# A change to a kernel

A Trainium2 kernel in raw Bass. Each change is traced through the code before it is run; then its result is given, and at the end why.

## The inputs

From the reference program:

~~~python
D_MODEL = 2048
BATCH = 1
SEQ = 256
DEPTH = 1
N_MIXERS = 3
EPS = 1e-6
GLA_HEADS = 4
GLA_DK = D_MODEL // 2
GLA_DV = D_MODEL
GLA_HK = GLA_DK // GLA_HEADS
GLA_HV = GLA_DV // GLA_HEADS
GLA_RANK = 16
GLA_TAU = 16.0
GLA_CHUNK = 64
GLA_IN = 2 * GLA_DK + 2 * GLA_DV + GLA_RANK
POOL_WINDOWS = (2, 4, 8, 16)
POOL_GROUPS = 4
POOL_GW = D_MODEL // POOL_GROUPS
DIFF_HEADS = 8
DIFF_HD = D_MODEL // DIFF_HEADS // 2
DIFF_VD = 2 * DIFF_HD
Q_BLOCK = 128
REL_BUCKETS = 32
REL_MAX_DIST = 128
FFN_HIDDEN = ((8 * D_MODEL + 3 * 256 - 1) // (3 * 256)) * 256
N_GLA = (DEPTH + 2) // N_MIXERS
N_POOL = (DEPTH + 1) // N_MIXERS
N_DIFF = DEPTH // N_MIXERS
D_HEAD = 128
NSA_HEADS = 8
NSA_KV_GROUPS = 2
NSA_Q_PER_KV = NSA_HEADS // NSA_KV_GROUPS
SB_HEADS = 8
MIX_WIDTH = (NSA_HEADS + SB_HEADS) * D_HEAD
NSA_KV_WIDTH = NSA_KV_GROUPS * D_HEAD
IN_WIDTHS = (NSA_HEADS * D_HEAD,) + (NSA_KV_WIDTH,) * 6 + (NSA_HEADS * 3,) + (SB_HEADS * D_HEAD,) * 3
IN_COLS = sum(IN_WIDTHS)
def setup_inputs(seed=0):
    out = dict(first_inputs(seed))
    for name, value in second_inputs(seed + 1).items():
        if name != "x":
            out[name + "_2"] = value
    return out
def setup_inputs(seed=0):
    import zlib
    import numpy as np
    out = dict(_drawn_inputs(seed))
    spreads = {}
    factors = {'gla_b_a': 3.096,
     'gla_g_norm': 5.999,
     't5_table_2': 3.016,
     'norm_mix_2': 5.576,
     'cmp_pos_k_2': 8.0,
     'cmp_pos_v_2': 8.0,
     'norm_mem_q_2': 8.0,
     'norm_mem_kv_2': 8.0,
     'norm_ffn_2': 58.432,
     'norm_final_2': 7.708}
    for name, (base, spread) in spreads.items():
        noise = np.random.default_rng([zlib.crc32(name.encode()), seed]).standard_normal(out[name].shape)
        drawn = base * np.exp(spread * noise) if base else spread * noise
        out[name] = __import__('jax').numpy.asarray(drawn.astype(out[name].dtype))
    for name, factor in factors.items():
        out[name] = (out[name] * factor).astype(out[name].dtype)
    return out
~~~

## The kernel

This version passes the check below. Parts that the changes do not touch are left out, as marked.

~~~python
import math
from contextlib import ExitStack
import numpy as np
import concourse.bass as bass
from concourse import mybir
P = 128
D = 2048
KD = D // P
TOK = 256
TT = TOK // P
GLA_H, GLA_DK, GLA_DV, GLA_RANK = 4, D // 2, D, 16
FFN = ((8 * D + 3 * 256 - 1) // (3 * 256)) * 256
NSA_H, NSA_G, SB_H, DH = 8, 2, 8, 128
NSA_R = NSA_H // NSA_G
CMP_LEN, CMP_STRIDE = 32, 16
N_CMP = (TOK - CMP_LEN) // CMP_STRIDE + 1
BUCKETS, MAX_DIST = 32, 128
MEM_H, N_MEM = 4, 256
PEER_H, PEER_K, PEER_KEYS = 8, 16, 128
PEER_E = PEER_H * PEER_K
NEG = -1e30
EPS = 1e-6
ATT_SCALE = DH ** -0.5
GLA_SCALE = (GLA_DK // GLA_H) ** -0.5
LEVELS = [64, 32, 16, 8, 4, 2, 1]
SB_START, SB_END = 16512, 229368
CH = 512
TILE = 2048
RING = 4
UNIT = TILE // 2
UNITS = 4
ROWS = 8
CHOICES = [(0, 0, 2), (0, 2, 5), (0, 5, 8), (1, 0, 3), (1, 3, 6), (1, 6, 8)]
DOT_ROUNDS = [[(0, 1, 1), (1, 3, 2), (3, 5, 3), (5, 7, 4), (7, 8, None)], [(0, 1, 5), (1, 8, None)]]
FREE = ROWS + 1
T_GLA_IN = 0
T_GLA_OUT = T_GLA_IN + 48
T_GU = T_GLA_OUT + 16
N_GU = 2 * FFN // CH
T_DOWN = T_GU + 4 * N_GU
N_DOWN = FFN // P
T_IN2 = T_DOWN + N_DOWN
T_CMP = T_IN2 + 44
T_OUT2 = T_CMP + 4
T_MEM = T_OUT2 + 16
T_MEMO = T_MEM + 12
T_PQ = T_MEMO + 4
N_TILES = T_PQ + 16
C_ID, C_ONE = 0, 128
C_AFTER = 256
C_SB = C_AFTER + 128
C_CV = C_SB + 384
C_I16 = C_CV + 32
N_KEPT = C_I16 + 16
C_DIAG = N_KEPT
C_LVL = C_DIAG + 128
C_OH = C_LVL + 128 * len(LEVELS)
N_CONST = C_OH + 512
W_G0, W_G1, W_GMIX, W_GMQ, W_GMKV, W_GFFN = 0, 16, 32, 48, 64, 80
W_BA, W_GN = 96, 104
W_GATE = 112
W_POS = W_GATE + 384
W_W2 = W_POS + 64
W_TAB = W_W2 + 256
W_KEPT = W_TAB + 8
W_ALR = W_KEPT
W_A2 = W_ALR + 256
N_PAR = W_A2 + 1024
# ... lines 69 to 93 left out
def gelu(ch, V, ALU, dve, sem, x, tmp, poly, tanh):
    ch.link(V.tensor_tensor(tmp, x, x, ALU.mult))
    ch.link(V.tensor_scalar(tmp, tmp, 0.044715, 1.0, ALU.mult, ALU.add))
    ch.mark(V.tensor_tensor(tmp, tmp, x, ALU.mult), poly)
    dve.wait_ge(sem(tanh), 1)
# ... lines 99 to 112 left out
def hybrid_block(nc, stream, par, consts, xT, memT, subk, gfin_row, u_tab, v_tab, bias_scratch, bias_rows, out, upto=99):
    f32, u32 = mybir.dt.float32, mybir.dt.uint32
    ALU = mybir.AluOpType
    ACT = mybir.ActivationFunctionType
    X = mybir.AxisListType.X
    with ExitStack() as ctx:
        def sb(name, shape, dt=f32):
            return ctx.enter_context(nc.sbuf_tensor(name, shape, dt))
        sems = {}
        def sem(name):
            if name not in sems:
                sems[name] = ctx.enter_context(nc.semaphore(name))
            return sems[name]
        f32r = mybir.dt.float32r
        at = SB_START
        def place(name, shape, dt=f32, at=at):
            return nc.alloc_sbuf_tensor_at(name, shape, dt, offset=at), at + 4 * int(np.prod(shape[1:]))
        rows, _ = place("rows", [P, ROWS, D])
        ring, at = place("ring", [P, RING, TILE], at=at)
        WH, at = place("WH", [P, UNITS, UNIT], f32r, at)
        WL, at = place("WL", [P, UNITS, UNIT], f32r, at)
        XT, at = place("XT", [P, KD, TOK], at=at)
        XR, _ = place("XR", [P, TT, D], at=at)
        HH, at = place("HH", [P, KD, TOK], f32r, at)
# ... lines 137 to 140 left out
        ps = ctx.enter_context(nc.psum_tensor("ps", [P, 8, 512], f32))
        N_ARENA = (SB_END - at) // 4
        ARENA_AT = at
        arena, _ = place("arena", [P, N_ARENA], at=at)
        def split_views(name, at, tiles):
            h, b = place(name + "_h", [P, tiles, TOK], f32r, ARENA_AT + 4 * at)
            l, b = place(name + "_l", [P, tiles, TOK], f32r, b)
            return h, l, (b - ARENA_AT) // 4
        def take(at, *shape, parts=P):
            n = int(np.prod(shape))
            assert at + n <= N_ARENA, (at, n)
            v = arena[0:parts, at:at + n]
            names = "abcd"[:len(shape)]
            if len(shape) > 1:
                v = v.rearrange(f"p ({' '.join(names)}) -> p {' '.join(names)}",
                                **{k: s for k, s in zip(names[1:], shape[1:])})
            return v, at + n
        ident, ones = CO[:, C_ID:C_ID + P], CO[:, C_ONE:C_ONE + P]
# ... lines 159 to 163 left out
        RS = XT
        SC, a = take(a, GLA_H, 3, P)
        TMP, a = take(a, 8, P)
        AT, _ = take(a - 8 * P, TOK, parts=GLA_RANK)
        GC, a = take(a, N_CONST - N_KEPT)
        GP, a = take(a, N_PAR - W_KEPT)
        QP, KP = QPK[:, 0:8, :], QPK[:, 8:16, :]
# ... lines 171 to 177 left out
        KSW, a = take(a, 4, TOK)
        VSW, a = take(a, TT, 4, P)
        QS, a = take(a, SB_H, TOK)
        KS, a = take(a, SB_H, TOK)
        VS, a = take(a, TT, SB_H * P)
        BIAS0, a = take(a, NSA_H, P)
        BIAS1, a = take(a, NSA_H, TOK)
        BIAS = [BIAS0, BIAS1]
        BLK, _ = take(a, 2, CMP_LEN, 2 * N_CMP)
        SBZ, b = take(a, 2, 384)
        SBA, b = take(b, 2, 384)
        SBF, b = take(b, 2, 384)
        SBW, b = take(b, 2, 384)
        L, a = take(a, 2, 4, TOK)
        SQ2, _ = take(a, KD, TOK)
        PT, a = take(a, 2, 1536)
        PTC1, a = take(a, NSA_R, TOK, parts=N_CMP)
        PTC0, _ = take(NSA_H * TOK, NSA_R, TOK, parts=N_CMP)
        PTCS = [PTC0, PTC1]
        GT, a = take(a, TT, 24)
        SM, a = take(a, 512)
        VC, a = take(a, 2, P, parts=N_CMP)
        PC, a = take(a, TT, NSA_H, N_CMP)
        GE, a = take(a, 4, 4 * N_CMP)
        ML, a = take(0, KD, TOK)
        MNH, MNL, _ = split_views("MN", a, KD)
        ME, a = take(a, TT, MEM_H, N_MEM)
        MPT, a = take(a, 2, MEM_H, TOK)
        MOH, MOL, a = split_views("MO", a, MEM_H)
        a = 3 * KD * TOK
        SQ3, a = take(a, KD, TOK)
        MK, a = take(a, MEM_H, TOK)
        MV, a = take(a, TT, MEM_H * P)
        MQ, a = take(a, MEM_H, TOK)
# ... lines 212 to 217 left out
        SQ4, _ = take(a, KD, TOK)
# ... lines 219 to 231 left out
        XN = XR
        JUNK = S2.rearrange("p a b -> p (a b)")
        GROW = SS.rearrange("p a b -> p (a b)")
        FIN = HN
# ... lines 236 to 240 left out
        TI, BI, BH, IDU, STG = (v.bitcast(u32) for v in (TI, BI, BH, IDU, STG))
        full = [sem(f"weight_tile_in_slot{s}") for s in range(RING)]
        hi_done = sem("weight_units_leading_part")
        split = sem("weight_units_split")
        used = sem("weight_units_multiplied")
        pair_free = [sem(f"chunk_pair{s}_read") for s in range(2)]
        c_tanh = sem("gu_tanh_done")
        NORMS = {
# ... lines 249 to 252 left out
        ACT_SQUARES = {"norm0": [0, 1], "norm1": [0, 1, 2], "norm2": [2, 0, 1], "memn": [0, 1], "norm3": [0, 1, 2], "norm4": [0, 1, 2]}
        DVE_SQUARES = {"norm0": [2, 3], "norm1": [3], "norm2": [3], "memn": [2, 3], "norm3": [3], "norm4": [3]}
        def wait_norm(eng, step, name):
            eng.wait_ge(sem(step + "_ready"), NORMS[step].index(name) + 1)
        def wait_square(eng, name, g):
            for side, groups in (("act", ACT_SQUARES), ("dve", DVE_SQUARES)):
                if g in groups[name]:
                    before = sum(len(groups[m]) for m in NORMS["sums"][:NORMS["sums"].index(name)])
                    eng.wait_ge(sem(f"squares_{side}"), before + groups[name].index(g) + 1)
        def norm_group(name, g):
            return 4 * NORMS["sums"].index(name) + g + 1
        class Chain:
            def __init__(self, eng, name):
                self.eng, self.sem, self.n, self.off = eng, sem(name), 0, 0
            def post(self, ins):
                self.n += 1
                ins.then_inc(self.sem, 1)
            def join(self):
                self.eng.wait_ge(self.sem, self.off + self.n)
            def link(self, ins):
                self.post(ins)
                self.join()
            def mark(self, ins, name):
                self.link(ins)
                self.eng.sem_inc(sem(name), 1)
        def half_tile(t, at):
            return t[:, at % UNITS, :]
        def raw_half(u):
            return ring[:, u // 2 % RING, (u % 2) * UNIT:(u % 2 + 1) * UNIT]
        def split_hi(act, u, i=0):
            if u % 2 == 0:
                act.wait_ge(full[u // 2 % RING], 16 * (u // 2 // RING + 1) + i * 32)
            if u >= UNITS:
                act.wait_ge(used, i * 16 + (u - UNITS + 1))
                act.wait_ge(sem("params_in"), 32)
            nc.scalar.activation(half_tile(WH, u), raw_half(u), ACT.Copy).then_inc(hi_done, 1)
        def split_lo(dve, u, i=0):
            dve.wait_ge(hi_done, i * 16 + (u + 1))
            dve.wait_ge(sem("params_in"), 32)
            nc.vector.tensor_tensor(half_tile(WL, u), raw_half(u), half_tile(WH, u).bitcast(f32), ALU.subtract).then_inc(split, 1)
        class Splitter:
            def __init__(self, eng, step):
                self.eng, self.step, self.next = eng, step, 0
            def until(self, tiles):
                while self.next < min(2 * tiles + UNITS, 2 * n_all):
                    self.step(self.eng, self.next)
                    self.next += 1
# ... lines 300 to 306 left out
        def pair(c):
            return ps[:, 2 * (c % 2):2 * (c % 2) + 2, :]
        def pair_sub(c):
            return pair(c).rearrange("p b (s t) -> p (b s) t", t=TOK)
        block = ctx.enter_context(nc.Block())
        @block.sync
        def _(sp):
# ... lines 314 to 318 left out
            for s in range(RING):
                sp.dma_start(ring[:, s, :], stream[s]).then_inc(full[s], 16)
            with sp.Fori(1, n_all // RING) as i:
                for s in range(RING):
                    sp.wait_ge(split, i * (2 * RING) + 2 * (s + 1 - RING))
                    sp.dma_start(ring[:, s, :], stream[bass.ds(i * RING + s, 1)].rearrange("a p n -> (a p) n")).then_inc(full[s], 16)
            if upto < 8:
                sp.wait_ge(sem("end"), 1)
# ... lines 327 to 331 left out
        def _(pe):
            mm = nc.tensor.matmul
            def three(o, pairs, start, stop):
                for n, (l, r) in enumerate(pairs):
                    last = mm(o, l, r, start=start and n == 0, stop=stop and n == 2)
                return last
            def chunk(c, t, rhs, form, tiles=4, i=0, i_pair=0, ready=None):
                xh, xl = rhs
                pe.wait_ge(pair_free[c % 2], c // 2 + 1 + i_pair)
                for u in range(2 * t, 2 * (t + tiles)):
                    if ready and u % 2 == 0:
                        name, count = ready
                        pe.wait_ge(sem(name), count + (u // 2 - t))
                    pe.wait_ge(split, i * 16 + (u + 1))
                    wh, wl = (half_tile(w, u).rearrange("p (k n) -> p k n", k=2) for w in (WH, WL))
                    for k in range(2):
# ... lines 348 to 355 left out
                        else:
                            o = pair(c)
                            for s in range(TT):
                                h, l = xh[:, kt, s * P:(s + 1) * P], xl[:, kt, s * P:(s + 1) * P]
                                last = three(o[:, s, :], ((h, wh[:, k, :]), (h, wl[:, k, :]), (l, wh[:, k, :])),
                                             start=first, stop=end)
                    last.then_inc(used, 1)
            def chunks(c, t, count, rhs, form, ready):
                with pe.Fori(0, count // 2) as i:
                    for j in range(2):
                        chunk(c + j, t + 4 * j, rhs, form, i=i, i_pair=i, ready=ready)
            def square_sum(name, src, groups, bank=4):
                order = (ACT_SQUARES[name] + DVE_SQUARES[name])
                for g in groups:
                    wait_square(pe, name, g)
                    for k in range(4):
                        last = mm(ps[:, bank, 0:TOK], ones, src[:, 4 * g + k, :], start=g == order[0] and k == 0,
                                  stop=g == order[3] and k == 3)
                if groups[-1] == order[3]:
                    last.then_inc(sem("sums_ready"), 1)
            XX = (HH, HL)
# ... lines 377 to 451 left out
            def down(j, i=0, first=False, end=False):
                if j % 4 == 0:
                    pe.wait_ge(sem("ffn_act_split"), i * 2 + (j // 4 + 1))
                for u in range(2 * (T_DOWN + j), 2 * (T_DOWN + j) + 2):
                    pe.wait_ge(split, i * 16 + (u + 1))
                    for m in range(8):
                        s = 8 * (u % 2) + m
                        h, l = half_tile(WH, u)[:, m * P:(m + 1) * P], half_tile(WL, u)[:, m * P:(m + 1) * P]
                        xh, xl = HH[:, j % 8, :], HL[:, j % 8, :]
                        last = three(allo[:, s, :], ((h, xh), (h, xl), (l, xh)),
                                     start=first and s % 2 == 0, stop=end and s % 2 == 1)
                    last.then_inc(used, 1)
            for j in range(8):
                down(j, first=j == 0)
# ... lines 466 to 475 left out
            for tt in range(TT):
                for k in range(KD):
                    last = mm(ps[:, 4, 64 * tt:64 * tt + 24], SQ2[:, k, tt * P:(tt + 1) * P],
                              PA[:, W_GATE + 24 * k:W_GATE + 24 * k + 24], start=k == 0, stop=k == KD - 1)
            last.then_inc(sem("gate_logits"), 1)
            pe.wait_ge(sem("blocks_ready"), 1)
            for kv in range(2):
                for j in range(4):
                    u = 2 * T_CMP + 4 * kv + j
                    pe.wait_ge(split, u + 1)
                    for l in range(8):
                        for part in (WH, WL):
                            last = mm(ps[:, 5 + kv, 0:2 * N_CMP], half_tile(part, u)[:, l * P:(l + 1) * P].bitcast(f32),
                                      BLK[:, kv, 8 * j + l, :], start=j + l == 0 and part is WH, stop=j == 3 and l == 7 and part is WL)
                    last.then_inc(used, 1)
            pe.wait_ge(sem("cmp_gelu"), 1)
            mm(ps[:, 7, 0:2 * N_CMP], PA[:, W_W2:W_W2 + P], GE[:, 0, 0:2 * N_CMP], start=True, stop=True)
            for g in range(NSA_G):
                last = mm(ps[0:N_CMP, 7, P + g * P:P + (g + 1) * P], GE[:, 0, 30 + g * N_CMP:30 + (g + 1) * N_CMP],
                          PA[:, W_W2 + P:W_W2 + 2 * P], start=True, stop=True)
            last.then_inc(sem("cmp_out"), 1)
            if upto < 5:
                return
            pe.wait_ge(sem("cmp_out_read"), 1)
            pe.wait_ge(sem("gates_ready"), 1)
# ... lines 501 to 508 left out
            def nsa_logits(n):
                g, b, tt = n // 4, n // 2 % 2, n % 2
                keys = (tt + 1) * P
                if n >= 2:
                    pe.wait_ge(sem("nsa_logits_read"), n - 1)
                elif n == 1:
                    pe.wait_ge(sem("cmp_logits_read"), 2)
                for r in range(NSA_R):
                    o = ps[:, 2 + 2 * (n % 2) + r // 2, (r % 2) * TOK:(r % 2) * TOK + keys]
                    last = mm(o, QN[:, NSA_R * g + r, tt * P:(tt + 1) * P], KSW[:, 2 * b + g, 0:keys],
                              start=True, stop=True)
                last.then_inc(sem("nsa_logits"), 1)
            def nsa_transposes(n):
                tt = n % 2
                pe.wait_ge(sem("nsa_p"), n + 1)
                pe.wait_ge(sem("transposes_read"), n + 4)
                for st in range(tt + 1):
                    for r in range(NSA_R):
                        last = nc.tensor.transpose(ps[:, 6 + st, r * P:(r + 1) * P], L[:, n % 2, r, st * P:(st + 1) * P], ident)
                last.then_inc(sem("transposes"), 1)
            def cmp_transposes(g, tt):
                n = 2 * g + tt
                pe.wait_ge(sem("cmp_p"), tt + 1)
                if n >= 2:
                    pe.wait_ge(sem("transposes_read"), n - 1)
                for r in range(NSA_R):
                    last = nc.tensor.transpose(ps[0:N_CMP, 6 + n % 2, r * P:(r + 1) * P], PC[:, tt, NSA_R * g + r, :], ident)
                last.then_inc(sem("transposes"), 1)
# ... lines 537 to 541 left out
            for g in range(NSA_G):
# ... lines 543 to 550 left out
                for r in range(NSA_R):
                    o = ps[:, r // 2, (r % 2) * TOK:(r % 2 + 1) * TOK]
                    mm(o, VC[:, g, :], PTCS[g][:, r, :], start=True, stop=False)
                    for b in range(2):
                        mm(o, VSW[:, 0, 2 * b + g, :], PT[:, b, r * TOK:(r + 1) * TOK], start=False, stop=False)
                        last = mm(o[:, P:TOK], VSW[:, 1, 2 * b + g, :], PT[:, b, 1024 + r * P:1024 + (r + 1) * P],
                                  start=False, stop=b == 1)
                last.then_inc(sem("nsa_o"), 1)
            after_mask = CO[:, C_AFTER:C_AFTER + P]
            pe.wait_ge(sem("nsa_o_read"), 2)
            for n in range(SB_H // 2):
                if n == 0:
                    pe.wait_ge(sem("nsa_logits_read"), 8)
                for j in range(2):
                    h = 2 * n + j
                    o = ps[:, j, :]
                    mm(o[:, 0:TOK], KS[:, h, 0:P], QS[:, h, :], start=True, stop=True)
                    last = mm(o[:, TOK:TOK + P], KS[:, h, P:TOK], QS[:, h, P:TOK], start=True, stop=True)
                last.then_inc(sem("sb_z"), 1)
                pe.wait_ge(sem("sb_fail"), n + 1)
                for j in range(2):
                    o = ps[:, 2 + j, :]
                    mm(o[:, 0:TOK], after_mask, SBF[:, j, 0:TOK], start=True, stop=False)
                    mm(o[:, P:TOK], ones, SBF[:, j, TOK:TOK + P], start=False, stop=False)
                    last = mm(o[:, TOK:TOK + P], after_mask, SBF[:, j, TOK:TOK + P], start=False, stop=True)
                last.then_inc(sem("sb_after"), 1)
                pe.wait_ge(sem("sb_w"), n + 1)
                if n:
                    pe.wait_ge(sem("sb_o_read"), n)
                for j in range(2):
# ... lines 581 to 583 left out
                    last = mm(o[:, P:TOK], VS[:, 1, h * P:(h + 1) * P], SBW[:, j, TOK:TOK + P], start=False, stop=True)
                last.then_inc(sem("sb_o"), 1)
            pe.wait_ge(sem("sb_o_read"), 4)
            c = chunk_of["out2"]
# ... lines 588 to 632 left out
            def turn(src, n0):
                for m in range(8):
                    n = n0 + m
                    tt, k0 = m // 4, 4 * (m % 4)
                    if n >= 4:
                        pe.wait_ge(sem("turned_read"), n - 3)
                    for k in range(4):
                        last = nc.tensor.transpose(ps[:, n % 4, k * P:(k + 1) * P], src[:, k0 + k, tt * P:(tt + 1) * P], ident)
                    last.then_inc(sem("turned"), 1)
# ... lines 642 to 650 left out
        def _(pool):
# ... lines 652 to 655 left out
            pool.wait_ge(sem("bias_row_masked"), 1)
            pool.dma_start(bias_scratch, rstd[0:NSA_H, 2:4, :].rearrange("h a b -> h (a b)")).then_inc(sem("bias_stored"), 16)
            pool.wait_ge(sem("bias_stored"), 16)
            row = bass.AP(bias_scratch.tensor, 0, [[0, P], [512, NSA_H], [1, 512]])
# ... lines 660 to 686 left out
            pool.wait_ge(sem("nsa_o"), 2)
# ... lines 688 to 719 left out
        def _(act):
            ch = Chain(act, "act_chain")
            A = nc.scalar.activation
            W = Splitter(act, split_hi)
            def squares(name, src, dst, groups=None):
                for g in ACT_SQUARES[name] if groups is None else groups:
                    A(dst[:, 4 * g:4 * g + 4, :], src[:, 4 * g:4 * g + 4, :], ACT.Square).then_inc(sem("squares_act"), 1)
            def root(name, cols):
                wait_norm(act, "means", name)
                ch.mark(A(cols, cols, ACT.Sqrt), "roots_ready")
            def leading(name, src, dst):
                for g in range(4):
                    act.wait_ge(sem("norm_scaled"), 4 * norm_group(name, g))
                    A(dst[:, 4 * g:4 * g + 4, :], src[:, 4 * g:4 * g + 4, :], ACT.Copy).then_inc(sem("norm_leading"), 1)
# ... lines 734 to 753 left out
            def gla_chunk(n):
                c = 4 + n
                W.until(4 * c + 4)
                act.wait_ge(used, 8 * c + 8)
                if n < 4:
                    ch.link(A(VN[:, :, n * CH:(n + 1) * CH], pair(c), ACT.Copy))
                    act.sem_inc(pair_free[c % 2], 1)
                    act.sem_inc(sem("v_ready"), 1)
                else:
                    m = n - 4
                    ch.mark(A(RS[:, 4 * m:4 * m + 4, :], pair_sub(c), ACT.Tanh, scale=0.5), "r_tanh")
            def level_exp(n):
                act.wait_ge(sem("level_diff"), n)
                ch.mark(A(flat, flat, ACT.Exp), "level_exp")
# ... lines 768 to 780 left out
            for h in range(GLA_H):
                act.wait_ge(sem("gla_y"), h + 1)
                A(HH[:, 4 * h:4 * h + 4, :], QPK[:, 4 * h:4 * h + 4, :], ACT.Copy).then_inc(sem("gla_y_leading"), 1)
            act.dma_start(XT[:, :, :], xT).then_inc(sem("x_in"), 16)
            for n in range(4):
# ... lines 786 to 794 left out
            with act.Fori(0, N_GU // 2) as i:
                for j in range(2):
                    for u in range(2 * (T_GU + 4 * j) + UNITS, 2 * (T_GU + 4 * j + 4) + UNITS):
                        split_hi(act, u, i)
                    act.wait_ge(used, i * 16 + 2 * (T_GU + 4 * j + 4))
                    act.wait_ge(sem("gu_half"), i * 2 + (j + 1))
                    act.wait_ge(sem("params_in"), 32)
                    g = ps[:, 2 * ((c0 + j) % 2), :]
                    A(TH[:, j, :, :], g.rearrange("p (s t) -> p s t", t=TOK), ACT.Tanh, scale=0.5).then_inc(c_tanh, 1)
            act.wait_ge(c_tanh, N_GU)
            with act.Fori(0, N_DOWN // 8) as i:
# ... lines 806 to 820 left out
            for n, form in enumerate("TTTTNTTTTNN"):
                W.until(T_IN2 + 4 * n + 4)
                act.wait_ge(used, 2 * (T_IN2 + 4 * n + 4))
                ch.link(A(dst[n], pair_sub(c + n) if form == "T" else pair(c + n), ACT.Copy))
                act.sem_inc(pair_free[(c + n) % 2], 1)
                act.sem_inc(sem("in2_ready"), 1)
            act.wait_ge(sem("gate_logits"), 1)
            for tt in range(TT):
                ch.link(A(GT[:, tt, :], ps[:, 4, 64 * tt:64 * tt + 24], ACT.Tanh, scale=0.5))
            act.sem_inc(sem("gates_tanh"), 1)
            W.until(T_CMP + 4)
            act.wait_ge(sem("cmp_poly"), 1)
            ch.mark(A(GE[:, 2, :], GE[:, 2, :], ACT.Tanh, scale=math.sqrt(2 / math.pi)), "cmp_tanh")
            act.wait_ge(sem("cmp_out"), 1)
            ch.link(A(GE[:, 1, 0:2 * N_CMP], ps[:, 7, 0:2 * N_CMP], ACT.Copy))
            ch.mark(A(VC[:, :, :], ps[0:N_CMP, 7, P:3 * P].rearrange("p (a b) -> p a b", b=P), ACT.Copy), "cmp_out_read")
            if upto < 5:
                return
            for tt in range(TT):
                act.wait_ge(sem("cmp_sub"), tt + 1)
# ... lines 841 to 847 left out
            def nsa_exp(n):
                tt = n % 2
                keys = (tt + 1) * P
                act.wait_ge(sem("nsa_max"), n + 1)
                for r in range(NSA_R):
                    ch.post(A(L[:, n % 2, r, 0:keys], L[:, n % 2, r, 0:keys], ACT.Exp, bias=SM[:, 8 * (n % 2) + r:8 * (n % 2) + r + 1],
                              accum_out=SM[:, 16 + 8 * (n % 2) + r:16 + 8 * (n % 2) + r + 1]))
                ch.join()
                act.sem_inc(sem("nsa_exp"), 1)
            def nsa_pt(n):
                g, b, tt = n // 4, n // 2 % 2, n % 2
                act.wait_ge(sem("transposes"), 4 + n + 1)
                if n == 4:
                    act.wait_ge(sem("nsa_o"), 1)
                ch.post(A(PT[:, b, 0:1024].rearrange("p (r t) -> p r t", t=TOK)[:, :, tt * P:(tt + 1) * P],
                          ps[:, 6, :].rearrange("p (r t) -> p r t", t=P), ACT.Copy))
                if tt:
                    ch.post(A(PT[:, b, 1024:1536], ps[:, 7, :], ACT.Copy))
                ch.join()
                act.sem_inc(sem("transposes_read"), 1)
            def nsa_o(g):
                act.wait_ge(sem("nsa_o"), g + 1)
                A(HH[:, 4 * g:4 * g + 4, :], ps[:, 0:2, :].rearrange("p b (s t) -> p (b s) t", t=TOK), ACT.Copy).then_inc(sem("attention_leading"), 1)
            nsa_exp(0)
            for n in range(8):
                if n + 1 < 8:
                    nsa_exp(n + 1)
                nsa_pt(n)
                if n == 4:
                    nsa_o(0)
            nsa_o(1)
            for n in range(SB_H // 2):
                act.wait_ge(sem("sb_z"), n + 1)
                ch.mark(A(SBZ, ps[:, 0:2, 0:384], ACT.Copy, scale=ATT_SCALE), "sb_z_read")
                act.wait_ge(sem("sb_abs"), n + 1)
                ch.link(A(SBA, SBA, ACT.Exp, scale=-1.0))
                ch.mark(A(SBA, SBA, ACT.Ln, bias=1.0), "sb_ln")
                act.wait_ge(sem("sb_arg"), n + 1)
                ch.mark(A(SBW, SBW, ACT.Exp), "sb_exp")
                act.wait_ge(sem("sb_o"), n + 1)
                A(HH[:, 8 + 2 * n:10 + 2 * n, :], ps[:, 4, :].rearrange("p (s t) -> p s t", t=TOK), ACT.Copy).then_inc(sem("attention_leading"), 1)
            if upto < 5:
                return
            act.wait_ge(sem("mem_in"), 16)
            squares("memn", ML, SQ3)
            W.until(T_OUT2 + 4)
            root("memn", rstd[:, 1, :])
            leading("memn", SQ3, MNH)
            W.until(T_OUT2 + 12)
            act.wait_ge(sem("norm_split"), norm_group("memn", 3))
# ... lines 898 to 905 left out
            for n, (d, form, name) in enumerate(((MK, "T", "mem_qk_ready"), (MV, "N", "mem_v_ready"), (MQ, "T", "mem_qk_ready"))):
                W.until(T_MEM + 4 * n + 4)
                act.wait_ge(used, 2 * (T_MEM + 4 * n + 4))
                ch.mark(A(d, pair_sub(c + n) if form == "T" else pair(c + n), ACT.Copy), name)
                act.sem_inc(pair_free[(c + n) % 2], 1)
# ... lines 911 to 927 left out
            act.wait_ge(sem("mem_o"), 1)
            A(MOH[:, :, :], ps[:, 4:6, :].rearrange("p b (s t) -> p (b s) t", t=TOK), ACT.Copy).then_inc(sem("mem_o_leading"), 1)
            for n in range(4):
                W.until(T_MEMO + n + 1)
# ... lines 932 to 939 left out
            for n in range(4):
                W.until(T_PQ + 4 * n + 4)
                act.wait_ge(used, 2 * (T_PQ + 4 * n + 4))
                ch.mark(A(PQ[:, 4 * n:4 * n + 4, :], pair_sub(c + n), ACT.Copy), "pq_ready")
                act.sem_inc(pair_free[(c + n) % 2], 1)
# ... lines 945 to 961 left out
        def _(dve):
            ch = Chain(dve, "dve_chain")
            V = nc.vector
            W = Splitter(dve, split_lo)
            def squares(name, src, dst):
                for g in DVE_SQUARES[name]:
                    v = src[:, 4 * g:4 * g + 4, :]
                    V.tensor_tensor(dst[:, 4 * g:4 * g + 4, :], v, v, ALU.mult).then_inc(sem("squares_dve"), 1)
            def rest(whole, lead, low, counter):
                V.tensor_tensor(low, whole, lead.bitcast(f32), ALU.subtract).then_inc(sem(counter), 1)
            def norm(name, src, gain, tmp, H, L, rs):
                bank = 5 if name == "norm3" else 4
# ... lines 974 to 986 left out
            def add_chunk(c, t, n, per, name):
                W.until(t + per * (n + 1))
                dve.wait_ge(used, 2 * (t + per * (n + 1)))
                x = XT[:, 4 * n:4 * n + 4, :]
                ch.mark(V.tensor_tensor(x, x, pair_sub(c + n), ALU.add), name)
                dve.sem_inc(pair_free[(c + n) % 2], 1)
# ... lines 993 to 1031 left out
            def level_q(n):
                dve.wait_ge(sem("level_exp"), n)
                if n >= 2:
                    dve.wait_ge(sem("level_scores"), n)
                if n == 1:
                    ins = V.tensor_tensor(QP[:, :, P:TOK], QK[:, 0:8, P:TOK], E[:, 0, :].rearrange("p (a b) -> p a b", b=P), ALU.mult)
                else:
                    m = LEVELS[n - 2]
                    qp = QP.rearrange("p a (b two m) -> p (a b) two m", two=2, m=m)[:, :, 1, :]
                    qq = QK[:, 0:8, :].rearrange("p a (b two m) -> p (a b) two m", two=2, m=m)[:, :, 1, :]
                    ins = V.tensor_tensor(qp, qq, E[:, 0, :].rearrange("p (a m) -> p a m", m=m), ALU.mult)
                ch.mark(ins, "level_factors_ready_q")
# ... lines 1044 to 1061 left out
            def r_chunk(m):
                c = 8 + m
                dve.wait_ge(sem("r_tanh"), m + 1)
                r = RS[:, 4 * m:4 * m + 4, :]
                ch.link(V.scalar_tensor_tensor(out=r.rearrange("p (a s) t -> p a (s t)", a=2), in0=r.rearrange("p (a s) t -> p a (s t)", a=2),
                                               scalar=1.0, in1=pair(c), op0=ALU.add, op1=ALU.mult))
                dve.sem_inc(pair_free[c % 2], 1)
# ... lines 1069 to 1115 left out
            with dve.Fori(0, N_GU // 2) as i:
                for j in range(2):
# ... lines 1118 to 1122 left out
                    V.scalar_tensor_tensor(out=G2U[:, j, :, :].rearrange("p s t -> p (s t)"), in0=TH[:, j, :, :].rearrange("p s t -> p (s t)"),
                                           scalar=1.0, in1=g, op0=ALU.add, op1=ALU.mult).then_inc(sem("gu_half"), 1)
                    dve.wait_ge(sem("gu_half"), i * 2 + (j + 3))
                    dve.wait_ge(sem("params_in"), 32)
# ... lines 1127 to 1131 left out
            def act_batch(b, i=0):
                if b < 2:
                    dve.wait_ge(used, 2 * T_DOWN)
                else:
                    dve.wait_ge(used, i * 16 + 2 * (T_DOWN + 4 * (b - 1)))
                dve.wait_ge(sem("params_in"), 32)
                rounds = not isinstance(i, int)
                src = AC[:, bass.ds(i * 8 + 4 * b, 4), :] if rounds else AC[:, 4 * b:4 * b + 4, :]
                s = slice(4 * (b % 2), 4 * (b % 2) + 4)
                V.tensor_scalar(HH[:, s, :], src, 1.0, None, ALU.mult).then_inc(sem("ffn_act_leading"), 1)
                dve.wait_ge(sem("ffn_act_leading"), i * 2 + (b + 1))
                dve.wait_ge(sem("params_in"), 32)
# ... lines 1144 to 1155 left out
            W.until(T_IN2)
            dve.wait_ge(used, 2 * T_IN2)
            for n in ACT_SQUARES["norm2"] + DVE_SQUARES["norm2"]:
                x = XT[:, 4 * n:4 * n + 4, :]
# ... lines 1160 to 1174 left out
                                                src[:, :, hi:hi + N_CMP],
                                                pos.rearrange("p (l a) -> p l a", a=1).to_broadcast([P, 16, N_CMP]), ALU.add))
            ch.join()
            dve.sem_inc(sem("blocks_ready"), 1)
            for n in range(4, 11):
                W.until(T_IN2 + 4 * n + 4)
            W.until(T_CMP + 4)
            dve.wait_ge(sem("gates_tanh"), 1)
            ch.mark(V.tensor_scalar(GT, GT, 1.0, 0.5, ALU.add, ALU.mult), "gates_ready")
            dve.wait_ge(used, 2 * (T_CMP + 4))
            h3 = GE[:, 3, :].rearrange("p (a b) -> p a b", a=2)
            ch.link(V.tensor_copy(h3, ps[:, 5:7, 0:2 * N_CMP]))
            gelu(ch, V, ALU, dve, sem, GE[:, 3, :], GE[:, 2, :], "cmp_poly", "cmp_tanh")
            ch.link(V.scalar_tensor_tensor(out=GE[:, 0, :], in0=GE[:, 2, :], scalar=1.0, in1=GE[:, 3, :], op0=ALU.add, op1=ALU.mult))
            ch.mark(V.tensor_scalar(GE[:, 0, :], GE[:, 0, :], 0.5, None, ALU.mult), "cmp_gelu")
            if upto < 5:
                dve.wait_ge(sem("cmp_out_read"), 1)
                dve.wait_ge(sem("bias_in"), 32)
                dve.wait_ge(sem("in2_ready"), 11)
                dve.sem_inc(sem("end"), 1)
                return
# ... lines 1196 to 1222 left out
            def front(n):
                g, b, tt = n // 4, n // 2 % 2, n % 2
                keys = (tt + 1) * P
                dve.wait_ge(sem("nsa_logits"), n + 1)
                if n >= 2:
                    dve.wait_ge(sem("transposes"), 4 + n - 1)
                l = L[:, n % 2, :, 0:keys]
                o = ps[:, 2 + 2 * (n % 2):4 + 2 * (n % 2), :].rearrange("p b (s t) -> p (b s) t", t=TOK)[:, :, 0:keys]
                ch.mark(V.scalar_tensor_tensor(out=l, in0=o, scalar=ATT_SCALE, in1=BIAS[tt][:, NSA_R * g:NSA_R * (g + 1), 0:keys],
                                               op0=ALU.mult, op1=ALU.add), "nsa_logits_read")
                ch.mark(V.tensor_reduce(SM[:, 8 * (n % 2):8 * (n % 2) + 4], l, X, ALU.max, negate=True), "nsa_max")
            def back(n):
# ... lines 1235 to 1245 left out
                dve.sem_inc(sem("nsa_p"), 1)
            def nsa_o(g):
                dve.wait_ge(sem("attention_leading"), g + 1)
                s = slice(4 * g, 4 * g + 4)
                rest(ps[:, 0:2, :].rearrange("p b (s t) -> p (b s) t", t=TOK), HH[:, s, :], HL[:, s, :], "nsa_o_read")
            def sb_o(n):
                dve.wait_ge(sem("attention_leading"), 2 + n + 1)
                s = slice(8 + 2 * n, 10 + 2 * n)
                rest(ps[:, 4, :].rearrange("p (s t) -> p s t", t=TOK), HH[:, s, :], HL[:, s, :], "sb_o_read")
            front(0)
            for n in range(8):
                if n + 1 < 8:
                    front(n + 1)
                back(n)
                if n == 5:
                    nsa_o(0)
            nsa_o(1)
            mask = CO[:, C_SB:C_SB + 384].rearrange("p (a b) -> p a b", a=1).to_broadcast([P, 2, 384])
            for n in range(SB_H // 2):
                dve.wait_ge(sem("sb_z_read"), n + 1)
                if n == 0:
                    dve.wait_ge(sem("nsa_o"), 2)
                ch.mark(V.scalar_tensor_tensor(out=SBA, in0=SBZ, scalar=-1.0, in1=SBZ, op0=ALU.mult, op1=ALU.max), "sb_abs")
                dve.wait_ge(sem("sb_ln"), n + 1)
                ch.link(V.scalar_tensor_tensor(out=SBA, in0=SBZ, scalar=0.0, in1=SBA, op0=ALU.max, op1=ALU.add))
                ch.mark(V.scalar_tensor_tensor(out=SBF, in0=SBA, scalar=-1.0, in1=mask, op0=ALU.mult, op1=ALU.mult), "sb_fail")
                ch.link(V.tensor_tensor(SBZ, SBZ, SBA, ALU.subtract))
                dve.wait_ge(sem("sb_after"), n + 1)
                if n:
                    sb_o(n - 1)
                ch.mark(V.tensor_tensor(SBW, SBZ, ps[:, 2:4, 0:384], ALU.add), "sb_arg")
                dve.wait_ge(sem("sb_exp"), n + 1)
                ch.mark(V.tensor_tensor(SBW, SBW, mask, ALU.mult), "sb_w")
            sb_o(3)
            dve.wait_ge(sem("mem_in"), 16)
            squares("memn", ML, SQ3)
            c = chunk_of["out2"]
            add_chunk(c, T_OUT2, 0, 4, "out2_added")
            norm("memn", ML, W_GMKV, SQ3, MNH, MNL, rstd[:, 1, :])
            for n in range(1, 4):
# ... lines 1286 to 1417 left out
    def tiles(m):
        k, n = m.shape
        kk = 4
        return m.reshape(k // (kk * P), kk, P, n // CH, CH).transpose(3, 0, 2, 1, 4).reshape(-1, P, TILE)
# ... lines 1422 to 1424 left out
    q, kv, sbq = in2[:, :1024], in2[:, 1024:2560].reshape(D, 6, 256), in2[:, 2584:]
# ... lines 1426 to 1440 left out
    for n, kv in enumerate("kv"):
# ... lines 1442 to 1446 left out
def turned(x):
    return np.ascontiguousarray(x.T.reshape(KD, P, -1).transpose(1, 0, 2))
def kernel(**inputs):
# ... lines 1450 to 1466 left out
    args = [nc.dram_tensor(k, a.shape, dt, kind="ExternalInput").ap() for k, a in arrays.items()]
    args.append(nc.dram_tensor("bias_scratch", (NSA_H, 512), dt, kind="Internal").ap())
    args.append(nc.dram_tensor("bias_rows", (P, NSA_H, 512), dt, kind="Internal").ap())
    args.append(nc.dram_tensor("out", (P, TT, D), dt, kind="ExternalOutput").ap())
# ... lines 1471 to 1475 left out
~~~

## The check

Each version is built for the chip and then run in the instruction-level simulator with its race detector on. The run must end, and the outputs must be finite and agree with the reference within bounds. A version can fail by a data race, a semaphore race, a deadlock, NaN or inf, wrong values, a read of memory that it has not written, or a refusal by the build. The simulator fills memory that was never written with NaN and refuses most reads of bytes that still belong to an earlier tile. The race detector takes semaphore waits and drains, with what follows from them, as order. Queue order serves between TensorE's matmuls and transposes, except in the row-tile case below; on another engine it does not order a compute instruction's write after an earlier compute instruction's read, whatever the distance. It also counts as data races, when nothing orders them, two engines on one PSUM bank and 32-partition quadrant, reads included; two matmuls from different row tiles of one tiling mode into one bank and quadrant; and two Pool instructions in which different Q7 cores both read or both write the same 16 partitions, the cores being counted from each operand's start partition. A wait on an engine's compute instruction covers its earlier compute instructions. Most reads of SBUF or PSUM bytes last written under another tensor's name are refused, padding included.

## Change 1, to the kernel above

~~~diff
--- before.py
+++ after.py
@@ -184,7 +184,7 @@
         BIAS1, a = take(a, NSA_H, TOK)
         BIAS = [BIAS0, BIAS1]
         BLK, _ = take(a, 2, CMP_LEN, 2 * N_CMP)
-        SBZ, b = take(a, 2, 384)
+        SBZ, b = take(a, 2, 2, 384)
         SBA, b = take(b, 2, 384)
         SBF, b = take(b, 2, 384)
         SBW, b = take(b, 2, 384)
@@ -199,6 +199,7 @@
         VC, a = take(a, 2, P, parts=N_CMP)
         PC, a = take(a, TT, NSA_H, N_CMP)
         GE, a = take(a, 4, 4 * N_CMP)
+        HID, _ = take(a - 4 * 4 * N_CMP - TT * NSA_H * N_CMP, 2 * P, parts=2 * N_CMP)
         ML, a = take(0, KD, TOK)
         MNH, MNL, _ = split_views("MN", a, KD)
         ME, a = take(a, TT, MEM_H, N_MEM)
@@ -275,11 +276,17 @@
             def mark(self, ins, name):
                 self.link(ins)
                 self.eng.sem_inc(sem(name), 1)
+        def whole(u):
+            return T_CMP <= u // 2 < T_CMP + 4
         def half_tile(t, at):
             return t[:, at % UNITS, :]
         def raw_half(u):
             return ring[:, u // 2 % RING, (u % 2) * UNIT:(u % 2 + 1) * UNIT]
         def split_hi(act, u, i=0):
+            if whole(u):
+                act.wait_ge(hi_done, u)
+                act.sem_inc(hi_done, 1)
+                return
             if u % 2 == 0:
                 act.wait_ge(full[u // 2 % RING], 16 * (u // 2 // RING + 1) + i * 32)
             if u >= UNITS:
@@ -287,6 +294,11 @@
                 act.wait_ge(sem("params_in"), 32)
             nc.scalar.activation(half_tile(WH, u), raw_half(u), ACT.Copy).then_inc(hi_done, 1)
         def split_lo(dve, u, i=0):
+            if whole(u):
+                dve.wait_ge(used, u + 1)
+                dve.wait_ge(split, u)
+                dve.sem_inc(split, 1)
+                return
             dve.wait_ge(hi_done, i * 16 + (u + 1))
             dve.wait_ge(sem("params_in"), 32)
             nc.vector.tensor_tensor(half_tile(WL, u), raw_half(u), half_tile(WH, u).bitcast(f32), ALU.subtract).then_inc(split, 1)
@@ -482,12 +494,15 @@
             for kv in range(2):
                 for j in range(4):
                     u = 2 * T_CMP + 4 * kv + j
-                    pe.wait_ge(split, u + 1)
+                    pe.wait_ge(full[u // 2 % RING], 16 * (u // 2 // RING + 1))
                     for l in range(8):
-                        for part in (WH, WL):
-                            last = mm(ps[:, 5 + kv, 0:2 * N_CMP], half_tile(part, u)[:, l * P:(l + 1) * P].bitcast(f32),
-                                      BLK[:, kv, 8 * j + l, :], start=j + l == 0 and part is WH, stop=j == 3 and l == 7 and part is WL)
+                        last = mm(ps[0:2 * N_CMP, 5, kv * P:(kv + 1) * P], BLK[:, kv, 8 * j + l, :], raw_half(u)[:, l * P:(l + 1) * P],
+                                  start=j + l == 0, stop=j == 3 and l == 7)
                     last.then_inc(used, 1)
+            pe.wait_ge(sem("cmp_hidden"), 1)
+            for kv in range(2):
+                last = nc.tensor.transpose(ps[:, 6, kv * 2 * N_CMP:(kv + 1) * 2 * N_CMP], HID[:, kv * P:(kv + 1) * P], ident[0:2 * N_CMP, 0:2 * N_CMP])
+            last.then_inc(sem("cmp_turned"), 1)
             pe.wait_ge(sem("cmp_gelu"), 1)
             mm(ps[:, 7, 0:2 * N_CMP], PA[:, W_W2:W_W2 + P], GE[:, 0, 0:2 * N_CMP], start=True, stop=True)
             for g in range(NSA_G):
@@ -558,15 +573,20 @@
                 last.then_inc(sem("nsa_o"), 1)
             after_mask = CO[:, C_AFTER:C_AFTER + P]
             pe.wait_ge(sem("nsa_o_read"), 2)
-            for n in range(SB_H // 2):
-                if n == 0:
-                    pe.wait_ge(sem("nsa_logits_read"), 8)
+            def sb_z(n):
+                if n:
+                    pe.wait_ge(sem("sb_z_read"), n)
                 for j in range(2):
                     h = 2 * n + j
                     o = ps[:, j, :]
                     mm(o[:, 0:TOK], KS[:, h, 0:P], QS[:, h, :], start=True, stop=True)
                     last = mm(o[:, TOK:TOK + P], KS[:, h, P:TOK], QS[:, h, P:TOK], start=True, stop=True)
                 last.then_inc(sem("sb_z"), 1)
+            pe.wait_ge(sem("nsa_logits_read"), 8)
+            sb_z(0)
+            for n in range(SB_H // 2):
+                if n + 1 < SB_H // 2:
+                    sb_z(n + 1)
                 pe.wait_ge(sem("sb_fail"), n + 1)
                 for j in range(2):
                     o = ps[:, 2 + j, :]
@@ -828,6 +848,8 @@
             for tt in range(TT):
                 ch.link(A(GT[:, tt, :], ps[:, 4, 64 * tt:64 * tt + 24], ACT.Tanh, scale=0.5))
             act.sem_inc(sem("gates_tanh"), 1)
+            act.wait_ge(used, 2 * (T_CMP + 4))
+            ch.mark(A(HID, ps[0:2 * N_CMP, 5, 0:2 * P], ACT.Copy), "cmp_hidden")
             W.until(T_CMP + 4)
             act.wait_ge(sem("cmp_poly"), 1)
             ch.mark(A(GE[:, 2, :], GE[:, 2, :], ACT.Tanh, scale=math.sqrt(2 / math.pi)), "cmp_tanh")
@@ -876,16 +898,30 @@
                 if n == 4:
                     nsa_o(0)
             nsa_o(1)
-            for n in range(SB_H // 2):
+            def sb_z(n):
                 act.wait_ge(sem("sb_z"), n + 1)
-                ch.mark(A(SBZ, ps[:, 0:2, 0:384], ACT.Copy, scale=ATT_SCALE), "sb_z_read")
+                if n >= 2:
+                    act.wait_ge(sem("sb_arg"), n - 1)
+                ch.mark(A(SBZ[:, n % 2, :, :], ps[:, 0:2, 0:384], ACT.Copy, scale=ATT_SCALE), "sb_z_read")
+            def sb_ln(n):
                 act.wait_ge(sem("sb_abs"), n + 1)
                 ch.link(A(SBA, SBA, ACT.Exp, scale=-1.0))
                 ch.mark(A(SBA, SBA, ACT.Ln, bias=1.0), "sb_ln")
+            def sb_o(n):
+                act.wait_ge(sem("sb_o"), n + 1)
+                A(HH[:, 8 + 2 * n:10 + 2 * n, :], ps[:, 4, :].rearrange("p (s t) -> p s t", t=TOK), ACT.Copy).then_inc(sem("attention_leading"), 1)
+            sb_z(0)
+            sb_ln(0)
+            for n in range(SB_H // 2):
+                if n + 1 < SB_H // 2:
+                    sb_z(n + 1)
+                if n:
+                    sb_o(n - 1)
+                if n + 1 < SB_H // 2:
+                    sb_ln(n + 1)
                 act.wait_ge(sem("sb_arg"), n + 1)
                 ch.mark(A(SBW, SBW, ACT.Exp), "sb_exp")
-                act.wait_ge(sem("sb_o"), n + 1)
-                A(HH[:, 8 + 2 * n:10 + 2 * n, :], ps[:, 4, :].rearrange("p (s t) -> p s t", t=TOK), ACT.Copy).then_inc(sem("attention_leading"), 1)
+            sb_o(3)
             if upto < 5:
                 return
             act.wait_ge(sem("mem_in"), 16)
@@ -1181,9 +1217,8 @@
             W.until(T_CMP + 4)
             dve.wait_ge(sem("gates_tanh"), 1)
             ch.mark(V.tensor_scalar(GT, GT, 1.0, 0.5, ALU.add, ALU.mult), "gates_ready")
-            dve.wait_ge(used, 2 * (T_CMP + 4))
-            h3 = GE[:, 3, :].rearrange("p (a b) -> p a b", a=2)
-            ch.link(V.tensor_copy(h3, ps[:, 5:7, 0:2 * N_CMP]))
+            dve.wait_ge(sem("cmp_turned"), 1)
+            ch.link(V.tensor_copy(GE[:, 3, :], ps[:, 6, 0:4 * N_CMP]))
             gelu(ch, V, ALU, dve, sem, GE[:, 3, :], GE[:, 2, :], "cmp_poly", "cmp_tanh")
             ch.link(V.scalar_tensor_tensor(out=GE[:, 0, :], in0=GE[:, 2, :], scalar=1.0, in1=GE[:, 3, :], op0=ALU.add, op1=ALU.mult))
             ch.mark(V.tensor_scalar(GE[:, 0, :], GE[:, 0, :], 0.5, None, ALU.mult), "cmp_gelu")
@@ -1261,19 +1296,24 @@
                     nsa_o(0)
             nsa_o(1)
             mask = CO[:, C_SB:C_SB + 384].rearrange("p (a b) -> p a b", a=1).to_broadcast([P, 2, 384])
+            def sb_abs(n):
+                dve.wait_ge(sem("sb_z_read"), n + 1)
+                z = SBZ[:, n % 2, :, :]
+                ch.mark(V.scalar_tensor_tensor(out=SBA, in0=z, scalar=-1.0, in1=z, op0=ALU.mult, op1=ALU.max), "sb_abs")
+            dve.wait_ge(sem("nsa_o"), 2)
+            sb_abs(0)
             for n in range(SB_H // 2):
-                dve.wait_ge(sem("sb_z_read"), n + 1)
-                if n == 0:
-                    dve.wait_ge(sem("nsa_o"), 2)
-                ch.mark(V.scalar_tensor_tensor(out=SBA, in0=SBZ, scalar=-1.0, in1=SBZ, op0=ALU.mult, op1=ALU.max), "sb_abs")
+                z = SBZ[:, n % 2, :, :]
                 dve.wait_ge(sem("sb_ln"), n + 1)
-                ch.link(V.scalar_tensor_tensor(out=SBA, in0=SBZ, scalar=0.0, in1=SBA, op0=ALU.max, op1=ALU.add))
+                ch.link(V.scalar_tensor_tensor(out=SBA, in0=z, scalar=0.0, in1=SBA, op0=ALU.max, op1=ALU.add))
                 ch.mark(V.scalar_tensor_tensor(out=SBF, in0=SBA, scalar=-1.0, in1=mask, op0=ALU.mult, op1=ALU.mult), "sb_fail")
-                ch.link(V.tensor_tensor(SBZ, SBZ, SBA, ALU.subtract))
-                dve.wait_ge(sem("sb_after"), n + 1)
+                ch.link(V.tensor_tensor(z, z, SBA, ALU.subtract))
+                if n + 1 < SB_H // 2:
+                    sb_abs(n + 1)
                 if n:
                     sb_o(n - 1)
-                ch.mark(V.tensor_tensor(SBW, SBZ, ps[:, 2:4, 0:384], ALU.add), "sb_arg")
+                dve.wait_ge(sem("sb_after"), n + 1)
+                ch.mark(V.tensor_tensor(SBW, z, ps[:, 2:4, 0:384], ALU.add), "sb_arg")
                 dve.wait_ge(sem("sb_exp"), n + 1)
                 ch.mark(V.tensor_tensor(SBW, SBW, mask, ALU.mult), "sb_w")
             sb_o(3)
~~~

### Trace

Step 1. Hunks in order.
- SBZ grows from [2,384] to [2,2,384], so SBA, SBF and SBW each move up by 768 floats in the arena.
- HID: new arena view, 30 partitions by 256 floats, starting at PC.
- `whole(u)`: units of tiles T_CMP..T_CMP+3 skip both splits; `split_hi` and `split_lo` only move `hi_done` and `split`.
- PE compress: operands swapped, raw ring read, output bank 5 partitions 0-29, then two transposes to bank 6; new `cmp_hidden` and `cmp_turned`.
- PE SB loop: `sb_z(n+1)` is issued ahead, gated by `sb_z_read`.
- ACT: HID copy; SB loop reordered with double-buffered SBZ.
- DVE: copies bank 6 to GE[:,3]; SB loop reordered.

Step 2. Numbers. FFN = 22*256 = 5632, N_GU = 22, T_DOWN = 152, N_DOWN = 44, T_IN2 = 196, T_CMP = 240, T_OUT2 = 244. Whole units are 480..487. The gate/up `Fori` passes static u near 2*64, so `whole` is false there. The down loop works from T_DOWN = 152 for 44 tiles, ending at 196. Its base unit is far from 480.

Step 3. Can PE read a ring slot too early or lose it too soon? Tile 240 is slot 0, and PE waits `full[0]` >= 16*61 = 976. Only sync's DMAs raise that semaphore, and the next DMA into slot 0 (tile 244) waits `split` >= 61*8 + 2*(0+1-4) = 482. DVE raises `split` to 481 and 482 only after `used` >= 481 and 482. That increment rides on PE's last matmul of the unit, and the skill's tensor page says matmuls complete in program order. The slot is protected on both sides.

Step 4. Could the sequencer increments overtake an engine one? ACT has `act.wait_ge(hi_done, u)` before `sem_inc`, and DVE has `dve.wait_ge(split, u)`. So unit 479's completion is counted before 480's. A waiter for 480 cannot be satisfied by the wrong increment.

Step 5. Deadlock around the skip? DVE's `until(T_CMP)` runs units below 484, so `split_lo(480)` waits `used` >= 481. PE needs `blocks_ready`, which DVE posts before its n = 4..10 loop. PE also needs all in2 units. DVE has split 479 before stopping at 480, and ACT's `split_hi` for 480..483 needs only `hi_done`. Tile 243's load needs `split` >= 480, which is available. PE therefore runs all eight units without further splits.

ACT waits `used` >= 488, writes HID, then `split_hi(488)` needs tile 244 (`split` >= 482) and `used` >= 485. Tile 245 needs `split` >= 484. DVE gives both from its whole units and then waits `hi_done` >= 489 from ACT. PE waits `cmp_hidden`, already on its way, and DVE then waits `cmp_turned`. No cycle appears.

Step 6. WH/WL reuse after the gap: unit 488 writes slot 0, last read by PE for unit 476. `used` >= 485 covers ACT's write, and DVE follows it through `hi_done`.

Step 7. Values. Formerly W.T @ BLK gave [128,30] per kv; now BLK.T @ W gives [30,128], and the transpose restores [128,30] at columns 0-29 and 30-59 of bank 6. GE[:,3,:] has 60 floats in the same (kv, column) order. WH + WL equals the raw weight. The kv = 1 start clears bits, not data, over bank 5 (PSUM page), and kv = 0's group is already finished. Its data stays.

Step 8. Legality. Stationary [128,30], moving [128,128] f32, output 30 partitions in one bank. The transpose takes in [30,128], identity [30,30], out [128,30], all fp32. ACT reads PSUM and writes SBUF. Shapes and memories agree.

Step 9. HID space. N_CMP = 15; PC is 240 floats and GE 240. HID's 256 cover PC and GE[:,0,0:16]. SQ2 is 4096 floats from L's end, exactly PT (3072) plus PTC1 (1024), so it stops before GT. GE[:,0] is written by DVE after `cmp_turned`, which follows PE's read of HID; PC serves later. Everything is the tensor `arena`, so no name changes. ACT's write follows earlier-phase PE readers through `used`.

Step 10. Banks in compress. Did dropping PE's `split` wait expose bank 5 or 6? DVE's reads of the FFN result precede `blocks_ready`. ACT reads bank 5 after `used` >= 488, and PE passes `cmp_hidden` before going on. DVE reads bank 6 after `cmp_turned`, and later writes of bank 6 follow `cmp_gelu`. No pair is left open.

Step 11. SB overlay. Relative to SBZ: SBZ 0-1535, SBA 1536-2303, SBF 2304-3071, SBW 3072-3839; L is 0-2047, PT 2048-5119. SBA now reaches PT, and DVE waits `nsa_o` >= 2 before `sb_abs(0)`, when PE's PT reads are over. SBZ[1] lies in L; ACT has already waited for transpose 12, which follows `nsa_p`. Both overlays are ordered.

Step 12. SB hazards.
- SBZ: ACT's `sb_z(2)` waits `sb_arg` >= 1, so the last reader of buffer 0 is done. `sb_z(3)` waits 2.
- SBA: `sb_abs(n+1)` comes after the linked `z - SBA`; ACT's Exp waits `sb_abs`, and DVE's next use waits `sb_ln`.
- SBF(n) is written after DVE waited `sb_after` n in the previous trip.
- SBW: `sb_o(n-1)` still precedes `sb_arg`, and waits `attention_leading`, hence PE's `sb_o` n.
- Banks 0-1: PE's `sb_z(n)` waits `sb_z_read` n. Banks 2-3: `sb_fail` n+1 follows `sb_arg` n. Bank 4: `sb_o_read` n stands.

Step 13. SB progress by hand.
- n = 0: ACT sb_z(0), sb_ln(0), sb_z(1). PE sb_z(1) needs `sb_z_read` 1. DVE gives fail 1, abs 2. ACT gives ln 2. DVE then takes `sb_after` 1 and gives arg 1; exp, w and o follow.
- n = 1: PE sb_z(2) needs read 2. ACT sb_z(2) needs arg 1, then sb_o(0) needs `sb_o` 1, giving leading 3. DVE abs 3 needs read 3, issued before ACT's sb_o(0). DVE sb_o(0) gives read 1, which PE's second output waits for.
- n = 3: no lookahead; ACT sb_o(2), then exp 4, w 4, `sb_o` 4, and the final sb_o(3) pair. The loop drains.

Step 14. After the loop, SQ3 squares may land on SB bytes. ACT has waited `sb_o` 4, which follows `sb_w` 4 and all DVE uses of these buffers. The Pool lines after `nsa_o` >= 2 are left out; the printed ML view is at arena 0-4095, while at least 11264 floats precede SBZ.

Step 15. No fault found. The riskiest new access is PE reading the raw ring without a split, closed by `dve.wait_ge(used, u + 1)` ahead of the `split` increment. The forecast is a pass, with residual doubt in the left-out lines.

Verdict before the run: it passes the check (chance of passing: 88 in 100).

### Result

The version passed the check.

## Why change 1 passed

A near version failed with a semaphore race:

~~~text
SemaphoreRace: Activation (I-11716) increments semaphore 104:weight_units_leading_part from 480 to 481 and is not ordered after DVE (I-13858)'s wait for it >= 477, which can be met by Activation (I-11705) (incremented it to 477) and also by this update: on hardware the wait may pass after either.
~~~

From that version to this one:

~~~diff
--- before.py
+++ after.py
@@ -285,4 +285,5 @@
         def split_hi(act, u, i=0):
             if whole(u):
+                act.wait_ge(hi_done, u)
                 act.sem_inc(hi_done, 1)
                 return
@@ -296,4 +297,5 @@
             if whole(u):
                 dve.wait_ge(used, u + 1)
+                dve.wait_ge(split, u)
                 dve.sem_inc(split, 1)
                 return
~~~

The likeliest break is the switch from increments tied to an engine instruction to bare ones. `split_hi` for ordinary units uses `.then_inc(hi_done, 1)` on the activation, while a whole unit only does `act.sem_inc(hi_done, 1)`. The Trainium skill's PSUM page says a sequencer instruction waits only for earlier ones to be dispatched, not completed. Without a wait, unit 480's increment can land while activations of units before it are still running.

The near version's message shows this. The update from 480 to 481 could also meet DVE's wait for `>= 477`, which is `dve.wait_ge(hi_done, i * 16 + (u + 1))` for u = 476. DVE could then subtract a `WH` half not yet written. `act.wait_ge(hi_done, u)` closes it: at u = 480 all 480 earlier increments have landed, so the 481st cannot stand in for the 477th.

`dve.wait_ge(split, u)` does the same for `split`, whose earlier increments ride on `tensor_tensor`. That line missing alone was not run, and the message names only `weight_units_leading_part`. By the printed code it looks redundant: `dve.wait_ge(used, u + 1)` follows PE's matmuls of unit 479, which came after PE's wait for `split` >= 480, so every earlier `split` increment had already landed. The rule comes from the message and the skill page.

On a chip. No chip run of this version is shown, and a pass in the simulator leaves that open.

The trace in hindsight. The forecast was right. Step 4 decided it: it quoted both added waits and said why 480 cannot be met by the wrong increment; the message's own waiter, at 477, is covered by the same argument. The counts hold on recount: T_CMP 240, units 480 to 487, 976 on `full[0]`, 482 for tile 244 and 484 for tile 245, 240 floats each for PC and GE, and the SB overlay offsets. Step 10's statement on the reads of the FFN result and part of step 9 on earlier readers rest on left-out lines, and step 14 leaves the Pool lines open. The pass settles these for the simulator only.

To carry over. When a change replaces an increment attached to an engine instruction by a bare `sem_inc` on the same semaphore, check that, for each wait that does not count it, the bare one is ordered after that wait or after the increments which that wait counted; a wait by the engine for that semaphore to hold every earlier increment is enough.
